# A change to a kernel

A Trainium2 kernel in raw Bass. Each change is traced through the code before it is run; then its result is given, and at the end why.

## The inputs

From the reference program:

~~~python
D_MODEL = 2048
BATCH = 1
SEQ = 512
DEPTH = 1
DEC_BATCH = 8
DEC_SEQ = 8
PAST_LEN = 4096
PAGE_SIZE = 128
HEAD_DIM = 128
N_Q_HEADS = 8
N_KV_HEADS = 2
ATTN_W = N_Q_HEADS * HEAD_DIM
KV_W = N_KV_HEADS * HEAD_DIM
LRU_W = D_MODEL // 2
N_LRU_BLOCKS = 8
LRU_BLOCK = LRU_W // N_LRU_BLOCKS
CONV_W = 4
LRU_C = 8.0
MIX_W = ATTN_W + LRU_W
IN_W = ATTN_W + 2 * KV_W + 2 * LRU_W
D_FF = 4 * D_MODEL
WINDOW = 128
ATTN_BLOCK = WINDOW
N_BUCKETS = 32
MAX_DISTANCE = 128
N_META = 16
EPS = 1e-6
kernel_name = "hymba_griffin_swa_sink_hybrid_step"
_drawn_inputs = setup_inputs
def setup_inputs(seed: int = 0) -> dict:
    key = jax.random.key(seed)
    ks = jax.random.split(key, 32)
    f32 = jnp.float32
    def nrm(k, shape, scale):
        return jax.random.normal(k, shape, f32) * scale
    kv_buf = min(WINDOW, PAST_LEN)
    u = jax.random.uniform(ks[15], (DEPTH, LRU_W), f32, 0.9, 0.999)
    a0 = u ** (1.0 / LRU_C)
    lru_lambda = jnp.log(a0) - jnp.log1p(-a0)
    return {
        "x_prompt": nrm(ks[0], (BATCH, SEQ, D_MODEL), 1.0),
        "x_sample": nrm(ks[1], (DEC_BATCH, DEC_SEQ, D_MODEL), 1.0),
        "cache_k_win": nrm(ks[2], (DEPTH, DEC_BATCH, kv_buf, N_KV_HEADS, HEAD_DIM), 1.0),
        "cache_v_win": nrm(ks[3], (DEPTH, DEC_BATCH, kv_buf, N_KV_HEADS, HEAD_DIM), 1.0),
        "state_conv": nrm(ks[4], (DEPTH, DEC_BATCH, CONV_W - 1, LRU_W), 1.0),
        "state_lru": nrm(ks[5], (DEPTH, DEC_BATCH, LRU_W), 0.5),
        "meta_tokens": nrm(ks[6], (N_META, D_MODEL), 1.0),
        "norm_mix_g": 1.0 + nrm(ks[7], (DEPTH, D_MODEL), 0.02),
        "w_in": nrm(ks[8], (DEPTH, D_MODEL, IN_W), D_MODEL ** -0.5),
        "conv_w": nrm(ks[9], (DEPTH, CONV_W, LRU_W), CONV_W ** -0.5),
        "conv_b": nrm(ks[10], (DEPTH, LRU_W), 0.01),
        "w_gate_a": nrm(ks[11], (DEPTH, N_LRU_BLOCKS, LRU_BLOCK, LRU_BLOCK), LRU_BLOCK ** -0.5),
        "b_gate_a": nrm(ks[12], (DEPTH, LRU_W), 0.01),
        "w_gate_x": nrm(ks[13], (DEPTH, N_LRU_BLOCKS, LRU_BLOCK, LRU_BLOCK), LRU_BLOCK ** -0.5),
        "b_gate_x": nrm(ks[14], (DEPTH, LRU_W), 0.01),
        "lru_lambda": lru_lambda,
        "attn_sinks": nrm(ks[16], (DEPTH, N_Q_HEADS), 1.0),
        "rel_bias": nrm(ks[17], (N_BUCKETS, N_Q_HEADS), 0.5),
        "attn_out_g": 1.0 + nrm(ks[18], (DEPTH, ATTN_W), 0.02),
        "rec_out_g": 1.0 + nrm(ks[19], (DEPTH, LRU_W), 0.02),
        "w_out": nrm(ks[20], (DEPTH, MIX_W, D_MODEL), MIX_W ** -0.5),
        "norm_mlp_g": 1.0 + nrm(ks[21], (DEPTH, D_MODEL), 0.02),
        "w_up": nrm(ks[22], (DEPTH, D_MODEL, D_FF), D_MODEL ** -0.5),
        "w_down": nrm(ks[23], (DEPTH, D_FF, D_MODEL), D_FF ** -0.5),
        "final_norm_g": 1.0 + nrm(ks[24], (D_MODEL,), 0.02),
    }
def setup_inputs(seed=0):
    import zlib
    import numpy as np
    out = dict(_drawn_inputs(seed))
    spreads = {}
    factors = {'b_gate_a': 24.069,
     'b_gate_x': 8.0,
     'attn_sinks': 8.0,
     'attn_out_g': 72.186,
     'rec_out_g': 68.452,
     'norm_mlp_g': 13.315,
     'final_norm_g': 22.616}
    for name, (base, spread) in spreads.items():
        noise = np.random.default_rng([zlib.crc32(name.encode()), seed]).standard_normal(out[name].shape)
        drawn = base * np.exp(spread * noise) if base else spread * noise
        out[name] = __import__('jax').numpy.asarray(drawn.astype(out[name].dtype))
    for name, factor in factors.items():
        out[name] = (out[name] * factor).astype(out[name].dtype)
    return out
~~~

## The kernel

This version passes the check below. Parts that the changes do not touch are left out, as marked.

~~~python
from contextlib import ExitStack
import numpy as np
import concourse.bass as bass
from concourse import mybir
F32 = mybir.dt.float32
F32R = mybir.dt.float32r
ALU = mybir.AluOpType
ACT = mybir.ActivationFunctionType
AX = mybir.AxisListType
P = 128
D_MODEL = 2048
SEQ = 512
# ... lines 13 to 25 left out
EPS = 1e-6
TP = META + SEQ
TS = DEC_B * DEC_T
# ... lines 29 to 31 left out
HA = TA // 2
KT = D_MODEL // P
BANK = 512
# ... lines 35 to 51 left out
NORM_HALF = [(0, HA), (HA, HA)]
# ... lines 53 to 70 left out
UP = D_FF // (2 * P)
DEPTH = KT // 2
DOWN = UP + DEPTH - 1
TILES2 = UP + DOWN
QSLOTS = DEPTH + 1
HW = HA
CW = 4 * HW
def window(v):
    if v < UP:
        return list(range(DEPTH))
    t = v - UP
    return list(range(max(0, t - DEPTH + 1), min(t + 1, UP)))
# ... lines 83 to 86 left out
def quad_at(v, j):
    return UP_SLOT[j] if v < UP else (DEPTH - 1 + j) % QSLOTS
def quad_number(v, j):
    return j if v < UP else DEPTH + j
# ... lines 91 to 97 stand in the diff
W_AT = [0]
for _v in range(TILES2):
# ... lines 100 to 106 stand in the diff
X3_SLOT = 4
def before(v):
    return max(w for w in range(v) if w not in PLAIN)
# ... lines 110 to 113 left out
HOMES = 11
HOME = []
for _v in range(TILES2):
    _t = _v - UP
    if 1 <= _t <= 3:
        HOME.append(1 + _t)
    elif _t > UP:
        HOME.append(5 + _t - UP - 1)
    else:
        HOME.append(_v % 2)
def stores_before(v):
    return sum(HOME[w] == HOME[v] for w in range(min(v, 2 * UP - 1)) if not UP <= w < FIRST_SEEDED)
def added_before(v):
    return sum(HOME[w] == HOME[v] for w in range(UP, min(v, FIRST_SEEDED)))
def loads_upto(v):
    return sum(HOME[w] == HOME[v] for w in range(FIRST_SEEDED, v + 1))
def norm_blocks(cols):
    c0, width = cols
    n = width // P
    return [c0 + t * P for t in range(n)] + [c0 + width - P], width - n * P
# ... lines 134 to 139 left out
        self.eng, self.sem, self.base, self.k = eng, sem, 0, 0
# ... lines 141 to 148 left out
def hymba_layer(nc, weights, x_t, params, consts, rel_bias, onehot, gy_mask, w_gates, cache_kt, cache_v,
# ... lines 150 to 152 left out
    hid_dram = nc.dram_tensor("hid_dram", [UP, P, CW], F32, kind="Internal").ap()
    hid_s = nc.dram_tensor("hid_s", [len(SUMMED), P, CW], F32, kind="Internal").ap()
    h_dram = nc.dram_tensor("h_dram", [DEPTH, P, CW], F32, kind="Internal").ap()
# ... lines 156 to 158 left out
    def region(size):
        at = top[0]
        top[0] = at + (size + 31) // 32 * 32
        return at
    def sb(name, shape, dt, offset):
        return nc.alloc_sbuf_tensor_at(name, [P] + shape, dt, offset=offset)
    def small(name, shape, dt=F32):
        return sb(name, shape, dt, region(4 * int(np.prod(shape))))
    QUAD = 2 * 7 * HW * 4
    CB = CW * 4
    quads_at = region(QSLOTS * QUAD)
# ... lines 170 to 190 left out
    nrm_b = small("nrm_b", [4, 6])
    lut = small("lut", [1])
    assert top[0] <= nc.sbuf_usable_end, top[0] - nc.sbuf_usable_end
    quad = sb("quad", [QSLOTS, 2, 7, HW], F32R, quads_at)
# ... lines 195 to 197 left out
    diff_b = sb("diff_b", [4, HW], F32, quads_at + 5 * QUAD)
# ... lines 199 to 202 left out
    x3_raw = sb("x3_raw", [3, HW], F32, quads_at + X3_SLOT * QUAD + QUAD // 2)
    w_pair = sb("w_pair", [3, 2, SLAB_K, P], F32R, pairs_at)
    ramp = sb("ramp", [3, 4, HW], F32, quads_at + 6 * QUAD)
    fin = sb("fin", [3, 4, HW], F32, quads_at + 3 * QUAD)
    fin_b = sb("fin_b", [3, 4, HW], F32, quads_at + 4 * QUAD)
    fin_sq = sb("fin_sq", [4, HW], F32, stage_at + 2 * CB)
# ... lines 209 to 215 stand in the diff
        if b < 2:
            return stage[:, b, :, :]
        if b < 5:
            return ramp[:, b - 2, :, :]
        return fin[:, b - 5, :, :] if b < 8 else fin_b[:, b - 8, :, :]
# ... lines 221 to 237 left out
    ident, ones = con[:, 0, :], con[:, 1, :]
# ... lines 239 to 251 left out
    at = reg_x
# ... lines 253 to 275 left out
    ps = ctx.enter_context(nc.psum_tensor("ps", [P, 8, BANK], F32))
    def sem(name):
        return ctx.enter_context(nc.semaphore(name))
# ... lines 279 to 297 left out
    sums_ready = sem("sums_ready")
    root_ready = sem("root_ready")
    var_ready = sem("var_ready")
    diag_ready = sem("diag_ready")
    spread_ready = sem("spread_ready")
# ... lines 303 to 349 left out
    wl_ready = sem("wl_ready")
    w_summed = sem("w_summed")
    prod_done = sem("prod_done")
    evac = sem("evac")
    s1_ready = sem("s1_ready")
    p4_ready = sem("p4_ready")
# ... lines 356 to 362 left out
    home_stored = [sem(f"home_stored{i}") for i in range(2)]
    home_added = [sem(f"home_added{i}") for i in range(2 + 3)]
    base_landed = [sem(f"base_landed{i}") for i in range(HOMES)]
# ... lines 366 to 373 left out
    s_landed = [sem(f"s_landed{i}") for i in range(2)]
    diff_hi = sem("diff_hi")
# ... lines 376 to 382 stand in the diff
    y_pool_ready = sem("y_pool_ready")
    stored = sem("stored")
# ... lines 385 to 387 left out
    def col(name, i=0, n=1):
        a = COL[name][0]
        return par[:, a + i:a + i + n]
# ... lines 391 to 398 left out
    def sample(buf, at):
        return buf[:, at:at + DEC_B * SEQ_S].rearrange("p (b t) -> p b t", b=DEC_B)
# ... lines 401 to 410 left out
    def w_block(v, b):
        return blk[:, (4 * v + b) % 6, 0:len(window(v)) * P]
# ... lines 413 to 448 left out
    def blk_wait(eng, v, b):
        eng.wait_ge(blk_landed[(4 * v + b) % 6], 16 * ((4 * v + b) // 6 + 1))
    block = ctx.enter_context(nc.Block())
    @block.sync
    def _(sp):
# ... lines 454 to 481 left out
        def w_load(v, b):
            if v >= TILES2:
                return
# ... lines 485 to 491 stand in the diff
            elif g == 5:
                sp.wait_ge(slab_used, SLABS)
            n = P * P * len(window(v))
            at = W_AT[v] + b * n
            sp.dma_start(w_block(v, b), w_mlp[at:at + n].rearrange("(p n) -> p n", p=P)).then_inc(blk_landed[g % 6], 16)
        def home_flat(v):
            return home(v).rearrange("p b n -> p (b n)")
        def store_hid(v):
            sp.wait_ge(hid_squared, v + 1)
            sp.dma_start(hid_dram[v], home_flat(v)).then_inc(home_stored[HOME[v]], 16)
        def store_sum(v):
            sp.wait_ge(evac, EV[v + 1])
            sp.dma_start(h_dram[(v - UP) % DEPTH], home_flat(v)).then_inc(home_stored[HOME[v]], 16)
        def base_load(v):
# ... lines 506 to 508 left out
            else:
                w = v - DEPTH
                if w < FIRST_SEEDED:
                    sp.wait_ge(home_added[HOME[w]], 16 * (added_before(w) + 1))
                else:
                    sp.wait_ge(home_stored[HOME[w]], 16 * (stores_before(w) + 1))
# ... lines 515 to 517 left out
        def upper_load(j):
# ... lines 519 to 521 left out
            sp.dma_start(quad_src(n)[:, 0:3, :].rearrange("p b n -> p (b n)"), hid_dram[j, :, 0:3 * HW]).then_inc(hid_landed, 16)
# ... lines 523 to 526 left out
        def hid_load(j):
# ... lines 528 to 533 left out
            sp.wait_ge(home_stored[HOME[j]], 16 * (stores_before(j) + 1))
            if j not in SUMMED:
                sp.dma_start(quad_src(n).rearrange("p b n -> p (b n)"), hid_dram[j]).then_inc(hid_landed, 16)
                return
            sp.dma_start(quad_src(n)[:, 0:3, :].rearrange("p b n -> p (b n)"), hid_dram[j, :, 0:3 * HW]).then_inc(hid_landed, 16)
# ... lines 539 to 541 left out
            sp.wait_ge(s_stored, 16 * (k + 1))
            sp.dma_start(diff_buf(n).rearrange("p b n -> p (b n)"), hid_s[k]).then_inc(s_landed[j % 2], 16)
        for b in range(4):
# ... lines 545 to 551 stand in the diff
                for b in (0, 1):
                    w_load(v + 2, b)
                sp.wait_ge(prod_done, PD[UP])
                sums_load(2)
                continue
            if v == 2 * UP - 1:
                sp.wait_ge(prod_done, PD[v])
                for t in (1, 2, 3):
                    base_load(2 * UP + t)
            if v == 2 * UP:
# ... lines 562 to 567 stand in the diff
                w_load(v + 1, 2)
                if v >= 1:
                    store_hid(v - 1)
            if FIRST_SEEDED - 1 <= v < 2 * UP and HOME[v + 1] < 2:
                base_load(v + 1)
            if v > UP:
                w_load(v + 1, 2)
            if v == UP - 1:
                sp.wait_ge(prod_done, PD[UP - 1] + 3)
                sp.dma_start(x3_raw[:, :, :], hid_dram[0:3, :, 3 * HW:CW].rearrange("j p n -> p j n")).then_inc(x3_landed, 16)
            w_load(v + 1, 3)
# ... lines 579 to 586 left out
            w_load(v + 2, 0)
            w_load(v + 2, 1)
            if v == UP + 1:
                hid_load(3)
            if v == UP + 1:
                store_hid(UP - 1)
            if v - 1 in SUMMED:
# ... lines 594 to 608 stand in the diff
            if b < 2:
                sp.wait_ge(home_stored[b], 16 * sum(HOME[w] == b for w in range(2 * UP - 1) if not UP <= w < FIRST_SEEDED))
            sp.wait_ge(home_added[b], 16 * sum(HOME[w] == b for w in range(UP, FIRST_SEEDED)))
        sp.wait_ge(stored, 16 * (2 + 16 + 3))
    @block.tensor
    def _(pe):
        def products(slot, k, buf, kk, first, last, meta=False):
# ... lines 616 to 618 left out
            for part, (w, lo) in enumerate(((wh, 0), (wh, 1), (wl, 0))):
                for half in range(2):
                    ins = nc.tensor.matmul(ps[:, banks[half], 0:width], w,
                                           act_tile(lo, kk)[:, c0 + half * width:c0 + (half + 1) * width],
# ... lines 623 to 650 left out
        def spread_half(src, bank):
            nc.tensor.matmul(ps[:, bank, 0:HW], ones, src, start=True, stop=True).then_inc(spread_ready, 1)
# ... lines 653 to 825 left out
        token_sums(acc, bank=4)
# ... lines 827 to 848 left out
        def bank_free(v, i):
# ... lines 850 to 862 left out
            else:
                at = {1: 1, 3: 2, 4: 4, 5: 5, 6: EVACS[v - 1]}[i]
# ... lines 865 to 915 left out
        def plain_unit(v):
            quads = window(v)
            for i, (k, f) in enumerate(((0, 0), (0, 1), (1, 1), (1, 0))):
# ... lines 919 to 936 left out
                ins.then_inc(prod_done, 1)
        def unit(v):
# ... lines 939 to 941 left out
            if v in PLAIN:
                plain_unit(v)
                return
            quads = window(v)
            newest = quad_number(v, quads[-1])
            for i in range(7):
                bank_free(v, i)
                pe.wait_ge(wl_ready, PD[v] + i + 1)
# ... lines 950 to 953 left out
                product(v, i, quads, True, True)
                if v == 1 and i == 0:
                    pe.wait_ge(diag_ready, 4)
                    spread_half(acc[:, 0:HW], 7)
# ... lines 958 to 986 stand in the diff
            act.wait_ge(raw_landed[slot % RAW], s * 8 + (16 - 8 * (slot % RAW)))
            if free:
                act.wait_ge(slab_used, s - (RING - 1))
            nc.scalar.activation(w_hi[slot][:, :, :], w_raw[:, slot % RAW, :].rearrange("p (k n) -> p k n", k=SLAB_K),
                                 ACT.Copy).then_inc(hi_ready, 1)
        def root(n, blocks=5, at=nrm):
            act.wait_ge(var_ready, n + 1)
            nc.scalar.activation(at[:, 0, 0:blocks], at[:, 1, 0:blocks], ACT.Sqrt).then_inc(root_ready, 1)
# ... lines 995 to 997 left out
        def x_high(k):
            nc.scalar.activation(act_tile(0, k)[:, :], x_raw[:, k, :], ACT.Copy, scale=col("g_mix", k))\
                .then_inc(xhi_ready, 1)
        def square_x(k):
            if k >= 3:
                act.wait_ge(x_added, k - 2)
            nc.scalar.activation(acc[:, :] if k == 0 else sq[:, k % 2, :], x_raw[:, k, :], ACT.Square).then_inc(x_squared, 1)
# ... lines 1005 to 1023 left out
        def tap0(n):
            act.wait_ge(group_out, n * 2 + 1)
            act.wait_ge(hist_ready, n + 1)
            nc.scalar.activation(xc[:, :], xp[:, 0:LT], ACT.Identity, bias=dcol("conv_b", n),
                                 scale=dcol("conv_w", n)).then_inc(tap0_ready, 1)
# ... lines 1029 to 1045 left out
        def gates(n):
# ... lines 1047 to 1056 left out
            nc.scalar.activation(t_a[:, :], t_a[:, :], ACT.Tanh, bias=sp2[:, bass.ds(n, 1)],
                                 scale=sp2[:, bass.ds(n, 1)]).then_inc(tau_ready, 1)
# ... lines 1059 to 1203 left out
        def store_h(j):
            act.wait_ge(e21_ready, j + 1)
            at = h_dram[j] if isinstance(j, int) else h_dram[bass.ds(j, 1)].rearrange("o p c -> (o p) c")
# ... lines 1207 to 1209 left out
        def gain_h(n):
# ... lines 1211 to 1213 left out
            nc.scalar.activation(quad_src(n)[:, 0:4:3, :], halves(h_tile(2 * n)), ACT.Copy,
                                 scale=col("g_mlp", 2 * n)).then_inc(u_ready, 1)
            nc.scalar.activation(quad_src(n)[:, 1:3, :], halves(h_tile(2 * n + 1)), ACT.Copy,
                                 scale=col("g_mlp", 2 * n + 1)).then_inc(u_ready, 1)
# ... lines 1218 to 1229 left out
        def quad_high(n):
# ... lines 1231 to 1248 left out
            else:
# ... lines 1250 to 1252 left out
                elif n <= DEPTH + 2:
                    act.wait_ge(prod_done, PD[UP - 1] + 3)
                else:
                    act.wait_ge(prod_done, PD[UP if n <= 2 * DEPTH else UP + n - DEPTH - 1])
            if EARLY <= n < DEPTH:
                nc.scalar.activation(quad[:, quad_slot(n), 0, 0, :], h_tile(2 * n)[:, 0:HW], ACT.Copy,
                                     scale=col("g_mlp", 2 * n))
                nc.scalar.activation(quad[:, quad_slot(n), 0, 1:3, :], halves(h_tile(2 * n + 1)), ACT.Copy,
                                     scale=col("g_mlp", 2 * n + 1)).then_inc(quad_hi, 1)
                return
            nc.scalar.activation(quad[:, quad_slot(n), 0, 0:3, :], quad_src(n)[:, 0:3, :], ACT.Copy).then_inc(quad_hi, 1)
        def diff_high(n):
# ... lines 1265 to 1268 left out
            if n == EARLY:
                act.wait_ge(rec_head, 2)
            if n in (DEPTH + 1, DEPTH + 2):
# ... lines 1272 to 1278 stand in the diff
                act.wait_ge(prod_done, o - 2)
            else:
                act.wait_ge(slab_used, SLABS - 3 + [0, 1, 3][i])
            if v in PLAIN:
                blk_wait(act, v, i)
            elif i in (0, 1, 6):
                blk_wait(act, v, {0: 0, 1: 3, 6: 2}[i])
# ... lines 1286 to 1291 stand in the diff
                act.wait_ge(base_landed[HOME[v]], 16 * loads_upto(v))
            if i == 2:
                act.wait_ge(p4_ready, STRASSEN[v])
            else:
                act.wait_ge(evac, EV[v - 1] + {1: 1, 5: 5, 6: EVACS[v - 1]}[i])
            nc.scalar.activation(ps[:, i, 0:HW], home(v)[:, {1: 0, 2: 3, 5: 2, 6: 1}[i], :], ACT.Copy,
                                 scale=1.0 if i in (1, 2) else -1.0).then_inc(seeded, 1)
        def square_hid(u):
            act.wait_ge(relu_ready, u + 1)
            nc.scalar.activation(home(u), home(u), ACT.Square).then_inc(hid_squared, 1)
        def first_product(v):
            act.wait_ge(prod_done, PD[v] + 1)
            if v >= 1:
                act.wait_ge(evac, EV[before(v)] + 2)
            nc.scalar.activation(part[:, 0, :], ps[:, 0, 0:HW], ACT.Copy).then_inc(s1_ready, 1)
        def fourth_product(v):
            act.wait_ge(prod_done, PD[v] + 3)
            if v >= 1:
                act.wait_ge(evac, EV[before(v)] + 4)
            nc.scalar.activation(part[:, 1, :], ps[:, 2, 0:HW], ACT.Copy).then_inc(p4_ready, 1)
        def x3_high():
            act.wait_ge(x3_landed, 16)
            nc.scalar.activation(quad[:, X3_SLOT, 0, 0:3, :], x3_raw[:, :, :], ACT.Copy).then_inc(x3_hi, 1)
        def plain_copy(v):
            act.wait_ge(prod_done, PD[v] + 4)
            home_free(act, v)
            nc.scalar.activation(home(v)[:, 0, :], ps[:, plain_bank(v), 0:HW], ACT.Copy).then_inc(plain_copied, 1)
# ... lines 1319 to 1333 left out
        def unit(v):
            if v in PLAIN:
# ... lines 1336 to 1342 stand in the diff
            if 2 <= v <= UP:
# ... lines 1344 to 1351 stand in the diff
            if v == 1:
                square_hid(0)
            if n is not None:
# ... lines 1355 to 1362 stand in the diff
                seed(v + 1, 2)
            w_round(v + 1, 1)
            if v == UP - 1:
                x3_high()
            if more:
# ... lines 1368 to 1372 left out
            if 2 * UP <= v < 2 * UP + 4:
                gain_fin(v - 2 * UP)
# ... lines 1375 to 1428 left out
        root(3)
        store_h(7)
        w_round(1, 2)
        def fin_square(f):
            v = 2 * UP - 1 + f
            act.wait_ge(evac, EV[v + 1])
            if f == 0:
                act.wait_ge(diff_lo, DEPTH + UP)
                nc.scalar.activation(fin_acc[:, :, :], home(v), ACT.Square).then_inc(fin_squared, 1)
            else:
                if f > 1:
                    act.wait_ge(fin_added, f - 1)
                nc.scalar.activation(fin_sq[:, :, :], home(v), ACT.Square).then_inc(fin_squared, 1)
        def gain_fin(f):
            v = 2 * UP - 1 + f
            act.wait_ge(fin_squared, f + 1)
            p = (f - 1) % DEPTH
            nc.scalar.activation(home(v)[:, 0:4:3, :], home(v)[:, 0:4:3, :], ACT.Copy, scale=col("g_fin", 2 * p))\
# ... lines 1447 to 1465 stand in the diff
        def w_low(s, slot, free=True):
            pool.wait_ge(raw_landed[slot % RAW], s * 8 + (16 - 8 * (slot % RAW)))
# ... lines 1468 to 1470 left out
            nc.gpsimd.tensor_tensor(w_lo[slot][:, :, :], w_raw[:, slot % RAW, :].rearrange("p (k n) -> p k n", k=SLAB_K),
                                    w_hi[slot][:, :, :].bitcast(F32), ALU.subtract).then_inc(lo_ready, 1)
# ... lines 1473 to 1554 left out
        def add_h(m, slot):
# ... lines 1556 to 1559 left out
            else:
                pool.wait_ge(h_added, m)
                nc.gpsimd.tensor_tensor(acc[:, META:T], acc[:, META:T], sq[:, slot, META:T], ALU.add).then_inc(h_added, 1)
# ... lines 1563 to 1575 left out
        for u in range(UP, FIRST_SEEDED):
            pool.wait_ge(evac, EV[u + 1])
            if u in PLAIN:
                pool.wait_ge(plain_copied, u - UP + 1)
            if UP < u < UP + 4:
# ... lines 1581 to 1588 stand in the diff
                nc.gpsimd.tensor_tensor(y, y, r, ALU.mult).then_inc(y_pool_ready, 1)
    @block.vector
    def _(dve):
        step = Steps(dve, dve_step)
        v = nc.vector
        def diagonals(n, features, cols=NORM_ALL, bank=7, at=nrm, dst=diag, meanwhile=None):
            starts, rest = norm_blocks(cols)
            nb = len(starts)
            full = (nb - 1) * P
            root, var, r, a = (at[:, i, 0:nb] for i in range(4))
            dve.wait_ge(sums_ready, n + 1)
            v.tensor_scalar(var, ps[:, bank, BANK - 8:BANK - 8 + nb], 1.0 / features, EPS, ALU.mult, ALU.add)\
                .then_inc(var_ready, 1)
            if meanwhile is not None:
                meanwhile()
            dve.wait_ge(var_ready, n + 1)
            dve.wait_ge(root_ready, n + 1)
            step(v.reciprocal(r, root))
# ... lines 1607 to 1664 left out
        diagonals(0, D_MODEL, NORM_X, meanwhile=lambda: slab_low(4))
# ... lines 1666 to 1742 left out
        step.base, step.k = first_base + NB * STEPS_REC, 0
# ... lines 1744 to 1839 left out
        def quad_diff(n):
# ... lines 1841 to 1850 left out
            v.tensor_tensor(d[:, 0:2, :], a1122, a21.to_broadcast([P, 2, HW]), ALU.subtract).then_inc(diff_ready, 1)
            dve.wait_ge(diff_ready, diffs_before(n) + 1)
            v.scalar_tensor_tensor(d[:, 2, :], d[:, 1, :], -1.0, a11, ALU.mult, ALU.subtract).then_inc(diff_ready, 1)
            dve.wait_ge(diff_ready, diffs_before(n) + 2)
            v.scalar_tensor_tensor(d[:, 3, :], a12, -1.0, d[:, 2, :], ALU.mult, ALU.subtract).then_inc(diff_ready, 1)
        def quad_low(n):
# ... lines 1857 to 1859 left out
            if EARLY <= n < DEPTH:
                hi, lo = (quad[:, quad_slot(n), i] for i in range(2))
                v.scalar_tensor_tensor(lo[:, 0, :], h_tile(2 * n)[:, 0:HW], col("g_mlp", 2 * n), hi[:, 0, :].bitcast(F32),
                                       ALU.mult, ALU.subtract)
                v.scalar_tensor_tensor(lo[:, 1:3, :], halves(h_tile(2 * n + 1)), col("g_mlp", 2 * n + 1),
                                       hi[:, 1:3, :].bitcast(F32), ALU.mult, ALU.subtract).then_inc(quad_lo, 1)
                return
            v.tensor_tensor(quad[:, quad_slot(n), 1, 0:3, :], quad_src(n)[:, 0:3, :], quad[:, quad_slot(n), 0, 0:3, :].bitcast(F32), ALU.subtract)\
                .then_inc(quad_lo, 1)
        def diff_low(n):
            dve.wait_ge(diff_hi, n + 1)
# ... lines 1871 to 1884 stand in the diff
                                (w_block(u, 3), w_t2[:, 0:len(window(u)) * P], w_block(u, 3), None),
                                (w_block(u, 1), w_block(u, 1), w_block(u, 2), None)][k]
            if waits is not None:
                blk_wait(dve, u, waits)
            if u == 0 and k == 1:
                dve.wait_ge(slab_used, SLABS - 2)
            if k in (0, 2):
                dve.wait_ge(wl_ready, PD[u] + 1 + k // 2)
            if k in (1, 2):
                dve.wait_ge(w_summed, 4 * STRASSEN[u] + k)
            v.tensor_tensor(dst, a, b, ALU.add).then_inc(w_summed, 1)
# ... lines 1896 to 1920 left out
        def bank(i):
# ... lines 1922 to 1986 left out
        def unit(u):
# ... lines 1988 to 2014 left out
            evac_c22(u)
            if u - 1 in SUMMED:
# ... lines 2017 to 2026 stand in the diff
                w_sum(u + 1, 2)
                evac_c21(u)
# ... lines 2029 to 2033 left out
            if EVACS[u] == 7:
# ... lines 2035 to 2038 left out
            w_sum(u + 1, 2)
            w_rest(u + 1, 2)
# ... lines 2041 to 2056 stand in the diff
        diagonals(2, LRU_W, NORM_ALL, bank=4)
        add_scaled(1, 1, h_tile(1), h_half)
        spread_out(2, rn_att, NORM_ALL)
# ... lines 2060 to 2141 left out
        diagonals(3, D_MODEL, dst=acc)
# ... lines 2143 to 2147 left out
        dve.wait_ge(h_stored, 48 * DEPTH)
        evac_u3(0)
        evac_c22(0)
# ... lines 2151 to 2192 stand in the diff
    if n < exact:
        return n
    large = exact + int(np.float32(np.log(np.float32(n) / exact)) / np.float32(np.log(WINDOW / exact)) * (BUCKETS - exact))
# ... lines 2196 to 2200 left out
def kernel(x_prompt, x_sample, cache_k_win, cache_v_win, state_conv, state_lru, meta_tokens, norm_mix_g, w_in, conv_w,
# ... lines 2202 to 2205 left out
    A = np.asarray
# ... lines 2207 to 2236 left out
    xs = A(x_sample).reshape(TS, D_MODEL)
# ... lines 2238 to 2294 left out
~~~

## The check

Each version is built for the chip and then run in the instruction-level simulator with its race detector on. The run must end, and the outputs must be finite and agree with the reference within bounds. A version can fail by a data race, a semaphore race, a deadlock, NaN or inf, wrong values, a read of memory that it has not written, or a refusal by the build. The simulator fills memory that was never written with NaN and refuses most reads of bytes that still belong to an earlier tile.

## Change 1, to the kernel above

~~~diff
--- before.py
+++ after.py
@@ -91,7 +91,7 @@
 SUMMED = range(1, DEPTH + 1)
 def diffs_before(n):
     return 3 * (n - sum(DEPTH + j < n for j in SUMMED))
-FIN_BANKS = [(3, 1), (7, 5)]
+FIN_BANKS = [6, 0]
 X_OPERAND = [0, 1, 2, 5, 4, 3, 6]
 SEEDED = [1, 2, 5, 6]
 W_FREED = [5, 6, 7, 3]
@@ -100,7 +100,10 @@
     W_AT.append(W_AT[-1] + 4 * P * P * len(window(_v)))
 PLAIN = (UP, UP + 1, UP + 2)
 FIRST_SEEDED = UP + DEPTH
-EVACS = [2 if _v in PLAIN else 7 if _v < UP or _v >= 2 * UP - 1 else 6 for _v in range(TILES2)]
+FIRST_END = TILES2 - 3
+X3_END_SLOT = 6
+END_SLOTS = (7, 8)
+EVACS = [0 if _v >= FIRST_END else 2 if _v in PLAIN else 7 if _v < UP or _v >= 2 * UP - 1 else 6 for _v in range(TILES2)]
 EV = [sum(EVACS[:_v]) for _v in range(TILES2 + 1)]
 PD = [sum(4 if _w in PLAIN else 7 for _w in range(_v)) for _v in range(TILES2 + 1)]
 STRASSEN = [sum(_w not in PLAIN for _w in range(_v)) for _v in range(TILES2 + 1)]
@@ -209,7 +212,11 @@
     fin_acc = sb("fin_acc", [4, HW], F32, stage_at + 3 * CB)
     fin_diag = sb("fin_diag", [2, HW], F32, quads_at + 5 * QUAD)
     fin_sum = sb("fin_sum", [2, HW], F32, quads_at + 5 * QUAD + 4 * HW * 4)
-    fin_last = sb("fin_last", [4, HW], F32, quads_at + 5 * QUAD + 6 * HW * 4)
+    end_sq = sb("end_sq", [3, 2, HW], F32, quads_at + 5 * QUAD + 6 * HW * 4)
+    x3_end_raw = sb("x3_end_raw", [3, HW], F32, quads_at + X3_END_SLOT * QUAD + QUAD // 2)
+    end_w = [sb("end_w0", [4, 2, 3, P], F32R, quads_at + END_SLOTS[0] * QUAD),
+             sb("end_w1", [4, 2, 2, P], F32R, quads_at + END_SLOTS[1] * QUAD),
+             sb("end_w2", [4, 2, 1, P], F32R, quads_at + END_SLOTS[1] * QUAD + 16 * P * 4)]
     fin_rb = sb("fin_rb", [2, HW], F32, quads_at + 5 * QUAD + 2 * HW * 4)
     def home(v):
         b = HOME[v]
@@ -376,7 +383,17 @@
     diff_lo = sem("diff_lo")
     fin_squared = sem("fin_squared")
     fin_added = sem("fin_added")
-    fin_summed = sem("fin_summed")
+    end_wh = sem("end_wh")
+    end_wl = sem("end_wl")
+    end_done = sem("end_done")
+    end_evac = sem("end_evac")
+    end_fixed = sem("end_fixed")
+    end_squared = sem("end_squared")
+    end_added = sem("end_added")
+    end_gained = sem("end_gained")
+    x3_end_landed = sem("x3_end_landed")
+    x3_end_hi = sem("x3_end_hi")
+    x3_end_lo = sem("x3_end_lo")
     fin_scaled = sem("fin_scaled")
     fin_rb_ready = sem("fin_rb_ready")
     y_ready = sem("y_ready")
@@ -485,7 +502,10 @@
             g = 4 * v + b
             if g >= 6:
                 vo, bo = divmod(g - 6, 4)
-                sp.wait_ge(wl_ready, PD[vo] + (bo + 1 if vo in PLAIN else W_FREED[bo]))
+                if vo >= FIRST_END:
+                    sp.wait_ge(end_wl, 4 * (vo - FIRST_END) + bo + 1)
+                else:
+                    sp.wait_ge(wl_ready, PD[vo] + (bo + 1 if vo in PLAIN else W_FREED[bo]))
             elif g == 3:
                 sp.wait_ge(hi_ready, SLABS)
                 sp.wait_ge(lo_ready, SLABS)
@@ -545,7 +565,7 @@
             w_load(0, b)
         w_load(1, 0)
         w_load(1, 1)
-        for v in range(TILES2):
+        for v in range(FIRST_END):
             if v == UP:
                 for b in (2, 3):
                     w_load(v + 1, b)
@@ -562,6 +582,12 @@
                 sp.wait_ge(prod_done, PD[v])
                 for t in (4, 5, 6):
                     base_load(2 * UP + t)
+            if v == FIRST_END - 2:
+                sp.wait_ge(prod_done, PD[v])
+                for j in (UP - 3, UP - 2, UP - 1):
+                    sp.wait_ge(home_stored[HOME[j]], 16 * (stores_before(j) + 1))
+                sp.dma_start(x3_end_raw[:, :, :], hid_dram[UP - 3:UP, :, 3 * HW:CW].rearrange("j p n -> p j n"))\
+                    .then_inc(x3_end_landed, 16)
             if FIRST_SEEDED < v <= 2 * UP - 1:
                 store_sum(v - 1)
             if v < UP:
@@ -594,15 +620,19 @@
                 k = SUMMED.index(v - 1)
                 sp.wait_ge(s_summed, 3 * k + 3)
                 sp.dma_start(hid_s[k], diff[:, :, :].rearrange("p b n -> p (b n)")).then_inc(s_stored, 16)
+        for b in (2, 3):
+            w_load(FIRST_END + 1, b)
+        for b in range(4):
+            w_load(FIRST_END + 2, b)
         def y_store(half, f):
             b = 2 * half
             sp.dma_start(y_t[(f - 1) % DEPTH, :, b:b + 2, :], home(2 * UP - 1 + f)[:, b:b + 2, :]).then_inc(stored, 16)
-        for half, f in ((1, 3), (1, 4), (1, 5), (1, 0), (1, 6), (1, 7), (1, 1), (0, 3), (0, 4), (1, 2), (0, 5), (0, 0),
-                        (0, 6), (0, 1), (0, 7), (0, 2)):
+        for half, f in ((0, 3), (0, 4), (0, 0), (0, 5), (0, 1), (0, 2), (0, 6), (0, 7), (1, 3), (1, 4), (1, 0), (1, 5),
+                        (1, 6), (1, 1), (1, 7), (1, 2)):
             if f < 3:
-                sp.wait_ge(y_pool_ready, (1 - half) * 3 + f + 1)
-            else:
-                sp.wait_ge(y_ready, (1 - half) * 5 + f - 2)
+                sp.wait_ge(y_pool_ready, half * 3 + f + 1)
+            else:
+                sp.wait_ge(y_ready, half * 5 + f - 2)
             y_store(half, f)
         sp.wait_ge(h_stored, 48 * DEPTH)
         for b in range(2 + 3):
@@ -958,29 +988,78 @@
                 if v == 1 and i == 2:
                     pe.wait_ge(rb_ready, 4)
                     spread_half(acc[:, HW:TA], 7)
-        for v in range(TILES2):
+        for v in range(FIRST_END):
             unit(v)
         def column_sums(src, half, opens=False):
             for t, c in enumerate(norm_blocks(NORM_HALF[0])[0]):
-                at = BANK - 8 + 3 * (1 - half) + t
+                at = BANK - 8 + 3 * half + t
                 ins = nc.tensor.matmul(ps[:, 7, at:at + 1], src[:, c:c + P], ones[:, 0:1], start=opens and t == 0, stop=True,
                                        skip_group_check=True)
             return ins
-        pe.wait_ge(fin_squared, 8)
-        column_sums(fin_last[:, 0, :], 0, True)
-        pe.wait_ge(fin_summed, 1)
-        column_sums(fin_sum[:, 0, :], 0)
+        def end_block(v, half, i):
+            e, quads = v - FIRST_END, window(v)
+            k, f = ((0, 0), (0, 1), (1, 1), (1, 0))[i]
+            if half:
+                if k == 0:
+                    pe.wait_ge(end_evac, e + 1)
+                if v == FIRST_END and i == 0:
+                    pe.wait_ge(x3_end_lo, 1)
+            else:
+                if k == 0 and e == 0 and f == 0:
+                    pe.wait_ge(s1_ready, STRASSEN[FIRST_END])
+                elif k == 0 and e == 1 and f == 0:
+                    pe.wait_ge(p4_ready, STRASSEN[FIRST_END])
+                elif k == 0:
+                    pe.wait_ge(evac, EV[FIRST_END - 1] + {1: 1, 3: 2, 4: 4, 5: 5}[2 * e + f])
+                pe.wait_ge(end_wl, 4 * e + i + 1)
+            bank = 2 * e + (1 - f if half else f)
+            for j in quads:
+                if k == 0 and half == 1:
+                    xs = [quad[:, X3_END_SLOT, lo, j - (UP - 3), :] for lo in range(2)]
+                else:
+                    xs = [quad[:, quad_at(v, j), lo, k + k * half, :] for lo in range(2)]
+                for step, (w, lo) in enumerate(((0, 0), (0, 1), (1, 0))):
+                    ins = nc.tensor.matmul(ps[:, bank, 0:HW], end_w[e][:, i, w, j - quads[0], :], xs[lo],
+                                           start=k == 0 and j == quads[0] and step == 0,
+                                           stop=k == 1 and j == quads[-1] and step == 2)
+            if i == 3 or (i == 2 and half and v == TILES2 - 1):
+                ins.then_inc(end_done, 1)
+        def end_spread(half):
+            pe.wait_ge(diag_ready, 5 + half)
+            if half:
+                pe.wait_ge(end_evac, 4)
+            else:
+                pe.wait_ge(evac, EV[FIRST_END])
+            spread_half(fin_diag[:, half, :], FIN_BANKS[half])
+        for v in range(FIRST_END, TILES2):
+            for i in range(4):
+                end_block(v, 0, i)
+        for i in range(4):
+            end_block(FIRST_END, 1, i)
+            if i == 1:
+                pe.wait_ge(end_added, 2)
+                column_sums(fin_sum[:, 0, :], 0, True)
+                pe.wait_ge(end_squared, 2)
+                column_sums(end_sq[:, 1, 0, :], 0)
+                column_sums(end_sq[:, 1, 1, :], 0)
+                pe.wait_ge(end_squared, 3)
+                column_sums(end_sq[:, 2, 0, :], 0)
+                column_sums(end_sq[:, 2, 1, :], 0).then_inc(sums_ready, 1)
+        end_spread(0)
+        for i in range(4):
+            end_block(FIRST_END + 1, 1, i)
+        for i in range(4):
+            end_block(FIRST_END + 2, 1, i)
+        pe.wait_ge(end_added, 4)
         column_sums(fin_sum[:, 1, :], 1)
-        pe.wait_ge(fin_squared, 9)
-        column_sums(fin_last[:, 2, :], 1)
-        pe.wait_ge(fin_squared, 10)
-        column_sums(fin_last[:, 3, :], 1)
-        pe.wait_ge(fin_squared, 11)
-        column_sums(fin_last[:, 1, :], 0).then_inc(sums_ready, 1)
-        for half in (1, 0):
-            pe.wait_ge(diag_ready, 6 - half)
-            for bank in FIN_BANKS[half]:
-                spread_half(fin_diag[:, half, :], bank)
+        pe.wait_ge(end_squared, 5)
+        column_sums(end_sq[:, 1, 0, :], 1)
+        column_sums(end_sq[:, 1, 1, :], 1)
+        pe.wait_ge(end_squared, 6)
+        column_sums(end_sq[:, 2, 0, :], 1)
+        pe.wait_ge(end_squared, 7)
+        column_sums(end_sq[:, 2, 1, :], 1).then_inc(sums_ready, 1)
+        end_spread(1)
     @block.scalar
     def _(act):
         def w_high(s, slot, free=True):
@@ -1272,7 +1351,7 @@
                 act.wait_ge(prod_done, PD[UP])
             nc.scalar.activation(quad[:, quad_slot(n), 0, 3:7, :], diff_buf(n), ACT.Copy).then_inc(diff_hi, 1)
         def w_round(v, i):
-            if v >= TILES2:
+            if v >= FIRST_END:
                 return
             o = PD[v] + i
             if o >= 3:
@@ -1286,6 +1365,11 @@
             else:
                 act.wait_ge(w_summed, 4 * STRASSEN[v] + {4: 1, 3: 2, 2: 3, 5: 4}[i])
             nc.scalar.activation(w_half(v, i, 0), w_operand(v, i), ACT.Copy).then_inc(wh_ready, 1)
+        def end_round(v, b):
+            act.wait_ge(prod_done, PD[FIRST_END - 1 if v == FIRST_END else FIRST_END])
+            blk_wait(act, v, b)
+            nc.scalar.activation(end_w[v - FIRST_END][:, b, 0, :, :], w_block(v, b).rearrange("p (k n) -> p k n", n=P), ACT.Copy)\
+                .then_inc(end_wh, 1)
         def seed(v, i):
             k = SEEDED.index(i)
             if k == 0:
@@ -1336,7 +1420,7 @@
                 plain_unit(v)
                 return
             n = quad_formed(v)
-            more = FIRST_SEEDED <= v + 1 < TILES2
+            more = FIRST_SEEDED <= v + 1 < FIRST_END
             first_product(v)
             w_round(v, 3)
             w_round(v, 4)
@@ -1344,8 +1428,6 @@
                 square_hid(v - 1)
             if upper_formed(v) is not None:
                 quad_high(n)
-            if v == TILES2 - 1:
-                fin_square(6)
             w_round(v, 5)
             fourth_product(v)
             w_round(v, 6)
@@ -1355,8 +1437,11 @@
                 diff_high(n)
             if v == UP - 1:
                 quad_high(DEPTH + 1)
-            if 2 * UP <= v < TILES2 - 1:
+            if v >= 2 * UP:
                 fin_square(v - 2 * UP)
+            if v == FIRST_END - 1:
+                for b in range(4):
+                    end_round(FIRST_END, b)
             w_round(v + 1, 0)
             if more:
                 seed(v + 1, 1)
@@ -1447,19 +1532,59 @@
                 .then_inc(fin_scaled, 1)
             nc.scalar.activation(home(v)[:, 1:3, :], home(v)[:, 1:3, :], ACT.Copy, scale=col("g_fin", 2 * p + 1))\
                 .then_inc(fin_scaled, 1)
-        for v in range(1, TILES2):
+        def x3_end_high():
+            act.wait_ge(x3_end_landed, 16)
+            nc.scalar.activation(quad[:, X3_END_SLOT, 0, 0:3, :], x3_end_raw[:, :, :], ACT.Copy).then_inc(x3_end_hi, 1)
+        def end_square(v, half):
+            e, b = v - FIRST_END, 2 * half
+            act.wait_ge(end_evac, 3 * half + e + 1)
+            if half:
+                act.wait_ge(sums_ready, 5)
+            if half and v == TILES2 - 1:
+                nc.scalar.activation(end_sq[:, e, 0, :], home(v)[:, b, :], ACT.Square).then_inc(end_squared, 1)
+                act.wait_ge(end_evac, 7)
+                nc.scalar.activation(end_sq[:, e, 1, :], home(v)[:, b + 1, :], ACT.Square).then_inc(end_squared, 1)
+                return
+            nc.scalar.activation(end_sq[:, e, :, :], home(v)[:, b:b + 2, :], ACT.Square).then_inc(end_squared, 1)
+        def end_gain(v, half):
+            act.wait_ge(end_squared, 3 * half + v - FIRST_END + 1)
+            p, b = (v - UP) % DEPTH, 2 * half
+            for k in range(2):
+                ins = nc.scalar.activation(home(v)[:, b + k, :], home(v)[:, b + k, :], ACT.Copy,
+                                           scale=col("g_fin", 2 * p + (0, 1, 1, 0)[b + k]))
+            ins.then_inc(end_gained, 1)
+        def end_root(half):
+            act.wait_ge(var_ready, 5 + half)
+            c = 3 * half
+            nc.scalar.activation(nrm_b[:, 0, c:c + 3], nrm_b[:, 1, c:c + 3], ACT.Sqrt).then_inc(root_ready, 1)
+        def end_rb(half):
+            act.wait_ge(spread_ready, 6 + half)
+            nc.scalar.activation(fin_rb[:, half, :], ps[:, FIN_BANKS[half], 0:HW], ACT.Copy).then_inc(fin_rb_ready, 1)
+        for v in range(1, FIRST_END):
             unit(v)
+        for b in range(4):
+            end_round(FIRST_END + 1, b)
+        for b in range(2):
+            end_round(FIRST_END + 2, b)
+        fin_square(4)
+        for b in range(2, 4):
+            end_round(FIRST_END + 2, b)
+        x3_end_high()
+        end_square(FIRST_END, 0)
         gain_fin(4)
-        gain_fin(5)
-        v = TILES2 - 1
-        for b, at in ((0, 1), (2, 5), (3, 6), (1, 7)):
-            act.wait_ge(evac, EV[v] + at)
-            nc.scalar.activation(fin_last[:, b, :], home(v)[:, b, :], ACT.Square).then_inc(fin_squared, 1)
-        root(4, 6, nrm_b)
-        gain_fin(6)
-        for half in (1, 0):
-            act.wait_ge(spread_ready, 9 - 2 * half)
-            nc.scalar.activation(fin_rb[:, half, :], ps[:, FIN_BANKS[half][1], 0:HW], ACT.Copy).then_inc(fin_rb_ready, 1)
+        end_square(FIRST_END + 1, 0)
+        end_gain(FIRST_END, 0)
+        end_square(FIRST_END + 2, 0)
+        end_root(0)
+        end_gain(FIRST_END + 1, 0)
+        end_rb(0)
+        end_square(FIRST_END, 1)
+        end_gain(FIRST_END, 1)
+        end_square(FIRST_END + 1, 1)
+        end_square(FIRST_END + 2, 1)
+        end_root(1)
+        end_gain(FIRST_END + 1, 1)
+        end_rb(1)
     @block.gpsimd
     def _(pool):
         step = Steps(pool, pool_step)
@@ -1581,8 +1706,8 @@
                 pool.wait_ge(prod_done, PD[UP + 3] + 3 * (u - UP) - 2)
             pool.dma_start(h_dram[u - UP], home(u).rearrange("p b n -> p (b n)"), accum_op=ALU.add).then_inc(home_added[HOME[u]], 16)
         pool.wait_ge(fin_scaled, 6)
-        for half in (1, 0):
-            pool.wait_ge(fin_rb_ready, 2 - half)
+        for half in (0, 1):
+            pool.wait_ge(fin_rb_ready, half + 1)
             r = fin_rb[:, half:half + 1, :].to_broadcast([P, 2, HW])
             for f in range(3):
                 y = home(2 * UP - 1 + f)[:, 2 * half:2 * half + 2, :]
@@ -1871,14 +1996,14 @@
             v.tensor_tensor(quad[:, quad_slot(n), 1, 3:7, :], diff_buf(n),
                             quad[:, quad_slot(n), 0, 3:7, :].bitcast(F32), ALU.subtract).then_inc(diff_lo, 1)
         def w_rest(u, i):
-            if u >= TILES2:
+            if u >= FIRST_END:
                 return
             dve.wait_ge(wh_ready, PD[u] + i + 1)
             if u == 0 and i == 1:
                 dve.wait_ge(slab_used, SLABS - 1)
             v.tensor_tensor(w_half(u, i, 1), w_operand(u, i), w_half(u, i, 0).bitcast(F32), ALU.subtract).then_inc(wl_ready, 1)
         def w_sum(u, k):
-            if u >= TILES2 or u in PLAIN:
+            if u >= FIRST_END or u in PLAIN:
                 return
             dst, a, b, waits = [(w_block(u, 0), w_block(u, 0), w_block(u, 1), 1),
                                 (w_t2[:, 0:len(window(u)) * P], w_block(u, 0), w_block(u, 2), 2),
@@ -2017,10 +2142,11 @@
                 hid_sums(u - 1)
             w_rest(u + 1, 0)
             w_sum(u + 1, 0)
-            if u == TILES2 - 1:
-                fin_add(6)
-                fin_fold()
+            if u == FIRST_END - 1:
+                end_rest(FIRST_END, 0)
             evac_c12(u)
+            if u == FIRST_END - 1:
+                end_rest(FIRST_END, 1)
             if UP < u < UP + 7:
                 w_rest(u + 1, 1)
                 w_sum(u + 1, 1)
@@ -2041,16 +2167,50 @@
             if u == UP - 1:
                 quad_low(DEPTH + 2)
             w_sum(u + 1, 3)
-            if 2 * UP < u < 2 * UP + 6:
+            if u == FIRST_END - 1:
+                end_rest(FIRST_END, 2)
+                end_rest(FIRST_END, 3)
+            if u > 2 * UP:
                 fin_add(u - 2 * UP)
         def fin_add(f):
             dve.wait_ge(fin_squared, f + 1)
             if f > 1:
                 dve.wait_ge(fin_added, f - 1)
             v.tensor_tensor(fin_acc[:, :, :], fin_acc[:, :, :], fin_sq[:, :, :], ALU.add).then_inc(fin_added, 1)
-        def fin_fold():
-            dve.wait_ge(fin_added, 6)
-            v.tensor_tensor(fin_sum[:, :, :], fin_acc[:, 0:4:2, :], fin_acc[:, 1:4:2, :], ALU.add).then_inc(fin_summed, 1)
+        def end_rest(u, b):
+            dve.wait_ge(end_wh, 4 * (u - FIRST_END) + b + 1)
+            w = end_w[u - FIRST_END]
+            v.tensor_tensor(w[:, b, 1, :, :], w_block(u, b).rearrange("p (k n) -> p k n", n=P), w[:, b, 0, :, :].bitcast(F32),
+                            ALU.subtract).then_inc(end_wl, 1)
+        def x3_end_low():
+            dve.wait_ge(x3_end_hi, 1)
+            v.tensor_tensor(quad[:, X3_END_SLOT, 1, 0:3, :], x3_end_raw[:, :, :],
+                            quad[:, X3_END_SLOT, 0, 0:3, :].bitcast(F32), ALU.subtract).then_inc(x3_end_lo, 1)
+        def end_fix(u):
+            dve.wait_ge(base_landed[HOME[u]], 16 * loads_upto(u))
+            v.tensor_tensor(home(u)[:, 3, :], home(u)[:, 3, :], home(u)[:, 2, :], ALU.subtract).then_inc(end_fixed, 1)
+        def end_out(u, half):
+            e = u - FIRST_END
+            dve.wait_ge(end_done, 3 * half + e + 1)
+            if half:
+                dve.wait_ge(end_fixed, e + 1)
+            else:
+                dve.wait_ge(base_landed[HOME[u]], 16 * loads_upto(u))
+            c, b = home(u), 2 * half
+            if half and u == TILES2 - 1:
+                v.tensor_tensor(c[:, b, :], c[:, b, :], ps[:, 2 * e, 0:HW], ALU.add).then_inc(end_evac, 1)
+                dve.wait_ge(end_done, 7)
+                v.tensor_tensor(c[:, b + 1, :], c[:, b + 1, :], ps[:, 2 * e + 1, 0:HW], ALU.add).then_inc(end_evac, 1)
+                return
+            v.tensor_tensor(c[:, b:b + 2, :], c[:, b:b + 2, :], ps[:, 2 * e:2 * e + 2, 0:HW], ALU.add).then_inc(end_evac, 1)
+        def end_add(half):
+            dve.wait_ge(end_squared, 3 * half + 1)
+            dve.wait_ge(fin_added, 4)
+            a = fin_acc[:, 2 * half:2 * half + 2, :]
+            v.tensor_tensor(a, a, end_sq[:, 0, :, :], ALU.add).then_inc(end_added, 1)
+        def end_fold(half):
+            dve.wait_ge(end_added, 2 * half + 1)
+            v.tensor_tensor(fin_sum[:, half, :], fin_acc[:, 2 * half, :], fin_acc[:, 2 * half + 1, :], ALU.add).then_inc(end_added, 1)
         dve.wait_ge(rec_lo_ready, NB)
         dve.wait_ge(h_landed[0], 16)
         add_scaled(0, None, h_tile(0), h_half)
@@ -2151,42 +2311,72 @@
         evac_c12(0)
         evac_c22_rest(0)
         evac_c21(0)
-        for u in range(1, TILES2):
+        for u in range(1, FIRST_END):
             unit(u)
-        starts, rest = norm_blocks(NORM_HALF[0])
-        root, var, r, a = (nrm_b[:, i, 0:6] for i in range(4))
-        dve.wait_ge(sums_ready, 5)
-        v.tensor_scalar(var, ps[:, 7, BANK - 8:BANK - 2], 1.0 / D_MODEL, EPS, ALU.mult, ALU.add).then_inc(var_ready, 1)
-        dve.wait_ge(var_ready, 5)
-        dve.wait_ge(root_ready, 5)
-        step(v.reciprocal(r, root))
-        step(v.scalar_tensor_tensor(a, var, -0.5, r, ALU.mult, ALU.mult))
-        step(v.tensor_tensor(a, a, r, ALU.mult))
-        step(v.scalar_tensor_tensor(r, a, 1.5, r, ALU.add, ALU.mult))
-        for half in (1, 0):
-            k = 3 * (1 - half)
-            v.tensor_tensor(fin_diag[:, half, 2 * P:HW], ident[:, P - rest:P], r[:, k + 2:k + 3].to_broadcast([P, rest]), ALU.mult)
+        def end_norm(half):
+            starts, rest = norm_blocks(NORM_HALF[0])
+            k = 3 * half
+            root, var, r, a = (nrm_b[:, i, k:k + 3] for i in range(4))
+            at = BANK - 8 + k
+            dve.wait_ge(sums_ready, 5 + half)
+            v.tensor_scalar(var, ps[:, 7, at:at + 3], 1.0 / D_MODEL, EPS, ALU.mult, ALU.add).then_inc(var_ready, 1)
+            dve.wait_ge(var_ready, 5 + half)
+            dve.wait_ge(root_ready, 5 + half)
+            step(v.reciprocal(r, root))
+            step(v.scalar_tensor_tensor(a, var, -0.5, r, ALU.mult, ALU.mult))
+            step(v.tensor_tensor(a, a, r, ALU.mult))
+            step(v.scalar_tensor_tensor(r, a, 1.5, r, ALU.add, ALU.mult))
+            v.tensor_tensor(fin_diag[:, half, 2 * P:HW], ident[:, P - rest:P], r[:, 2:3].to_broadcast([P, rest]), ALU.mult)
             v.tensor_tensor(fin_diag[:, half, 0:2 * P].rearrange("p (b n) -> p b n", n=P),
                             ident.rearrange("p (o n) -> p o n", o=1).to_broadcast([P, 2, P]),
-                            r[:, k:k + 2].rearrange("p (b o) -> p b o", o=1).to_broadcast([P, 2, P]),
+                            r[:, 0:2].rearrange("p (b o) -> p b o", o=1).to_broadcast([P, 2, P]),
                             ALU.mult).then_inc(diag_ready, 1)
-        for half in (1, 0):
-            bank = FIN_BANKS[half][0]
-            dve.wait_ge(spread_ready, 8 - 2 * half)
-            r = ps[:, bank:bank + 1, 0:HW]
-            for f in range(3, 8):
-                y = home(2 * UP - 1 + f)
-                if f < 7:
-                    if half == 1:
-                        dve.wait_ge(fin_scaled, 2 * f + 2)
-                    yh = y[:, 2 * half:2 * half + 2, :]
-                    v.tensor_tensor(yh, yh, r.to_broadcast([P, 2, HW]), ALU.mult).then_inc(y_ready, 1)
-                    continue
-                for b in range(2):
-                    k = 2 * half + b
-                    ins = v.scalar_tensor_tensor(y[:, k, :], y[:, k, :], col("g_fin", 2 * (DEPTH - 2) + (0, 1, 1, 0)[k]),
-                                                 ps[:, bank, 0:HW], ALU.mult, ALU.mult)
-                ins.then_inc(y_ready, 1)
+        def y_out(half, f):
+            u, b, bank = 2 * UP - 1 + f, 2 * half, FIN_BANKS[half]
+            dve.wait_ge(spread_ready, 6 + half)
+            y = home(u)
+            if f < 7:
+                if u < FIRST_END:
+                    dve.wait_ge(fin_scaled, 2 * f + 2)
+                else:
+                    dve.wait_ge(end_gained, 2 * half + u - FIRST_END + 1)
+                yh = y[:, b:b + 2, :]
+                v.tensor_tensor(yh, yh, ps[:, bank:bank + 1, 0:HW].to_broadcast([P, 2, HW]), ALU.mult).then_inc(y_ready, 1)
+                return
+            for k in (b, b + 1):
+                ins = v.scalar_tensor_tensor(y[:, k, :], y[:, k, :], col("g_fin", 2 * (DEPTH - 2) + (0, 1, 1, 0)[k]),
+                                             ps[:, bank, 0:HW], ALU.mult, ALU.mult)
+            ins.then_inc(y_ready, 1)
+        for b in range(4):
+            end_rest(FIRST_END + 1, b)
+        for b in range(2):
+            end_rest(FIRST_END + 2, b)
+        end_fix(FIRST_END)
+        fin_add(4)
+        for b in range(2, 4):
+            end_rest(FIRST_END + 2, b)
+        end_out(FIRST_END, 0)
+        x3_end_low()
+        end_fix(FIRST_END + 1)
+        end_fix(FIRST_END + 2)
+        end_add(0)
+        end_out(FIRST_END + 1, 0)
+        end_fold(0)
+        end_out(FIRST_END + 2, 0)
+        end_norm(0)
+        end_out(FIRST_END, 1)
+        y_out(0, 3)
+        y_out(0, 4)
+        end_add(1)
+        y_out(0, 5)
+        end_fold(1)
+        end_out(FIRST_END + 1, 1)
+        end_out(FIRST_END + 2, 1)
+        y_out(0, 6)
+        end_norm(1)
+        y_out(0, 7)
+        for f in range(3, 8):
+            y_out(1, f)
     return ctx
 def _rel_bucket(n):
     exact = BUCKETS // 2
~~~

### Trace

1. The diff in order.
- `FIN_BANKS` becomes `[6, 0]`, one bank per half instead of two.
- `FIRST_END`, `X3_END_SLOT`, `END_SLOTS` are new; `EVACS` is 0 from `FIRST_END`.
- `fin_last` becomes `end_sq`; `x3_end_raw` and three `end_w` buffers alias quad slots 6, 7, 8.
- `fin_summed` goes; eleven `end_*`/`x3_end_*` semaphores come.
- SP: release wait by `end_wl`, loop to `FIRST_END`, x3 load, trailing loads, half 0 stored first.
- PE: `end_block`, `column_sums`, `end_spread`.
- ACT: `end_round`, `end_square`, `end_gain`, `end_root`, `end_rb`.
- Pool: half order. DVE: `end_rest`, `end_fix`, `end_out`, `end_add`, `end_fold`, `end_norm`, `y_out`.

2. Numbers: UP=32, DEPTH=8, TILES2=71, FIRST_END=68, HW=296, QUAD=16576 bytes. Windows: tile 68 {29,30,31}, 69 {30,31}, 70 {31}. These match the 3, 2, 1 in `end_w`. `(DEPTH - 1 + j) % QSLOTS` puts j=29,30,31 in slots 0,1,2.

3. Overlays. `end_w0` is 12288 bytes in slot 7, whose j=27 is last used by tile 66; `end_round` waits `PD[67]`. `end_w1` takes 8192 bytes and `end_w2` 4096 after it in slot 8, whose j=28 is last used by tile 67; the wait is `PD[68]`. Slot 6 held j=26, last used by tile 65; SP waits `PD[66]` at v=66. `end_sq` covers bytes 7104 to 14208 of slot 5, past `fin_sum`. All fit.

4. `x3_end_raw` starts at QUAD//2 = 8288, the low half of slot 6. `x3_end_low` therefore writes over its own first input, element for element, after `x3_end_hi`. Its source, block 3 of `hid_dram[29:32]`, is guarded by `home_stored`.

5. Weight ring. g=278 (69,b2) frees g=272, vo=68, `end_wl>=1`; g=281 needs 4; g=283 needs 6. DVE raises 1 to 4 in unit 67 and 5 to 8 at the tail's start. ACT needs 70,b2 only after `fin_square(4)`; DVE has by then done `end_rest(69,0..1)` without needing ACT's later work. No cycle.

6. Are the weights plain and in the right order for direct products? The Strassen sums are w0+w1, +w2, +w3 and w1+w2, all additions. Those fit Winograd's terms when the k=1 activations and f=1 outputs are the sign-flipped ones: the differences `a1122 - a21`, `-d1 - a11`, `-a12 - d2` match the first, and the seed scale -1 on blocks 2 and 1 matches the second. Raw positive weights in the order (0,0),(0,1),(1,1),(1,0) are thus consistent, the order `plain_unit` also uses. The host packing itself is left out.

7. Bases. Tiles 60 to 62 have six evacuations, skipping the one that finishes block 3 (the removed `(3, 6)` shows block 3 final at evacuation 6 of 7). `end_fix` forms block3 - block2 before half 1. That agrees with this encoding as far as visible; the body of the skipped evacuation is not printed.

8. Operands. Half 0 reads blocks 0,1 (`k + k*half`); half 1 reads block 2 for k=1 and the new slot-6 block 3 for k=0. Banks: half 0 is 2e+f to blocks 0,1; half 1 is 2e+(1-f), so f=1 reaches block 2 and f=0 block 3. `end_out` adds exactly those.

9. Bank release on PE. Bank 0 `s1_ready`, bank 2 `p4_ready`, banks 1,3,4,5 `EV[67]` + 1,2,4,5, the mapping in `bank_free`. Half 1 waits `end_evac>=e+1`. The last tile signals 6 after f=1 and 7 after f=0; DVE then reads bank 4 while PE writes 5.

10. Norm sums. Half 0 opens bank 7 at column 504; columns 504 to 506 accumulate. Half 1 uses 507 to 509 with bits cleared by that first start. The zero region is the whole bank on the quadrants the matmul writes, as the Trainium skill's PSUM page states, so overwrite then add is right. DVE's read of half 0 precedes `diag_ready`, which PE awaits before half 1 sums. Tiles 63 to 68 are in `fin_acc`, 69 and 70 directly in `end_sq`: complete.

11. Counts. `fin_squared` 5, `fin_added` 4, `end_added` 1,2,3,4, `end_squared` 1 to 7, `end_evac` 1 to 7, `end_gained` 1 to 4. `y_out(1,5)` waits 3 and `y_out(1,6)` 4, in ACT's order. `y_ready` half*5+f-2 and `y_pool_ready` half*3+f+1 match the producers. The old spread waits were 6 to 9; the new 6 and 7 continue the same base.

12. Reuse of `end_sq[0]`: ACT's half 1 write waits `sums_ready>=5`, which PE reaches only after `end_added>=2`. `end_sq[1]`, `[2]` are covered by the same signal, attached to the last matmul.

13. Tail progress. PE does tile 68 half 1 before `end_spread(0)`, so `end_out(68,1)` gets `end_done>=4`. ACT's `end_square(68,1)` gets `end_evac>=4` after `end_rb(0)`; DVE's `end_add(1)` follows. `sums_ready` 6 follows `end_squared` 7. Every queue drains.

14. Spread banks. Bank 6 is written after `evac>=EV[68]`, bank 0 after `end_evac>=4`; both are free of earlier readers. Who reads them next? ACT: `act.wait_ge(spread_ready, 6 + half)` then `ps[:, FIN_BANKS[half], 0:HW]` into `fin_rb`. DVE: `dve.wait_ge(spread_ready, 6 + half)` then `ps[:, bank:bank + 1, 0:HW]`. Both wait the same value and read the same bank.

15. Does another line order them? For half 0, `y_out(0, 3)` waits besides only `fin_scaled>=8`, raised before `end_rb(0)`. `fin_rb_ready` is awaited by Pool alone. For half 1, DVE goes from `y_out(0,7)` into five `y_out(1,f)` and ACT from `end_gain(69,1)` into `end_rb(1)`, released by the same matmul. Nothing separates them. The removed code wrote each spread twice: DVE read `FIN_BANKS[half][0]`, ACT `FIN_BANKS[half][1]`. That separation has gone.

16. The Trainium skill's PSUM page counts a ScalarE read with a VectorE read of one bank and quadrant as a collision, with wrong data for the readers. Whether the detector reports two reads is not stated by any printed line.

17. Weighing. Loads, overlays, products, norms and counts close. The one open access pair is the ACT and DVE read of bank 6, then bank 0, with nothing between them. The forecast is a PSUM bank conflict, first at `end_rb(0)` against `y_out(0, 3)` and again, more surely overlapping, for half 1; if the detector ignores pairs of reads, the version should pass.

Verdict before the run: it fails with a data race (chance of passing: 48 in 100).

### Result

The version failed with a data race.

~~~text
PsumBankConflict: PSUM bank conflict (core 0): DVE READ(ps) and the earlier Activation READ(ps) both use PSUM bank 6, partitions 0-31, and nothing orders them: the earlier instruction is Activation instruction #1292 and engine DVE is only synchronized with Activation instructions through #1289.
Prior Instruction I-18925 : ACT Activation wait:S[spread_ready]>=6 out=[dt.float32@fin_rb_88_set:[[576, 128], [1, 288]]] in=[dt.float32@ps_set+3072:[[4096, 128], [1, 288]], 0, 1, 0] func=ActivationFunctionType.Copy  update:S[fin_rb_ready]++1
Current Instruction I-23693 : DVE TensorTensor wait:S[fin_scaled]>=8 out=[dt.float32@fin_77_set+1152:[[3456, 128], [1, 576]]] in=[dt.float32@fin_77_set+1152:[[3456, 128], [1, 576]], dt.float32@ps_set+3072:[[4096, 128], [0, 2], [1, 288]]] op=AluOpType.mult  update:S[y_ready]++1
~~~

## Trying a fix

Steps 14 to 17 found it: Activation #1292 is `end_rb(0)`, DVE's read is `y_out(0, 3)`, and offset 3072 is bank 6; `fin_scaled` 8 covers only Activation instructions through #1289. DVE must wait for `fin_rb_ready`; `half + 1` also covers bank 0, without another spread.

~~~diff
--- before.py
+++ after.py
@@ -2335,4 +2335,5 @@
             u, b, bank = 2 * UP - 1 + f, 2 * half, FIN_BANKS[half]
             dve.wait_ge(spread_ready, 6 + half)
+            dve.wait_ge(fin_rb_ready, half + 1)
             y = home(u)
             if f < 7:
~~~

`end_rb` raises `fin_rb_ready` on completing its read, so each `y_out` follows the ACT read of its bank. The new risk is a cycle: `end_rb(0)` needs `end_norm(0)`, and `end_rb(1)` needs `end_norm(1)`, both earlier in DVE's queue than the waiting calls, while ACT's intervening work needs no later `y_out`. Pool's counts stay. A fault hidden behind the first, in values or left-out lines, remains possible but looks less likely than a pass. Chance of passing: 86 in 100.

The patched version passed the check.

The run confirms the order for both halves, though it was not made on a chip. The patch cures the fault and gives up the overlap of ACT's copy with DVE's first multiply of each half. A second spread bank per half, as in the removed code, would be another place. In the cause, "`fin_scaled` 8 covers" through #1289 is false: `gain_fin(3)` raised it earlier; #1289 is likely `end_root(0)`, awaited as `root_ready` 5.

## Why change 1 failed

The deciding rule comes from the Trainium skill's PSUM page: two engines may not use one bank and quadrant unordered, even when both only read. The old kernel spread each half into two banks, `[(3, 1), (7, 5)]`, one per reader.

A run on a chip would go wrong whenever the reads overlap: that page measured `PSUM_COLLISION` (status 1004) and mostly wrong data for colliding ScalarE and VectorE reads. This kernel on a chip is not run.

The trace in hindsight. The forecast named the right fault. Steps 14 and 15 decided it. The result settles step 16's doubt: the detector does report two reads.

False numbers, all from one width:
- Step 2, "HW=296, QUAD=16576": the message prints 288 columns, so QUAD is 2·7·288·4 = 16128.
- Step 3, "bytes 7104 to 14208": 6912 to 13824.
- Step 4, "QUAD//2 = 8288": 8064.

The overlays still fit.

Steps 6 and 7 leaned on left-out host packing and evacuation code. Half 1's bank 0 pair was unordered by the code too, but no run reported it; the patched version orders it by the same line.

To carry over. When a change merges two PSUM copies of a value into one bank, list every engine that reads it: a ScalarE read and a VectorE read released by the same semaphore value still need an order, separate banks or separate quadrants of the bank.
